# A change to a kernel

A Trainium2 kernel in Tile for eight cores. Each change is traced through the code before it is run; then its result is given, and at the end why.

## The inputs

From the reference program:

~~~python
D_MODEL = 1024
BATCH = 1
SEQ = 256
DEPTH = 1
RET_HEADS = 8
RET_QK_DIM = 64
RET_V_DIM = 128
RET_CHUNK = 128
ROPE_BASE = 10000.0
MOBA_HEADS = 8
MOBA_HEAD_DIM = 64
MOBA_BLOCK = 256
MOBA_TOPK = 3
MOBA_Q_CHUNK = 32
REL_BUCKETS = 32
REL_MAX_DIST = 2048
PEER_HEADS = 8
PEER_N_KEYS = 128
PEER_N_EXPERTS = PEER_N_KEYS * PEER_N_KEYS
PEER_QUERY_DIM = 256
PEER_TOPK = 16
PEER_TOKEN_CHUNK = 128
NORM_EPS = 1e-6
NEG_INF = -1e30
RET_QK_W = RET_HEADS * RET_QK_DIM
RET_V_W = RET_HEADS * RET_V_DIM
MOBA_W = MOBA_HEADS * MOBA_HEAD_DIM
IN_SIZES = (RET_QK_W, RET_QK_W, RET_V_W, RET_V_W, MOBA_W, MOBA_W, MOBA_W, D_MODEL, D_MODEL)
IN_WIDTH = sum(IN_SIZES)
kernel_name = "hybrid_retention_moba_peer_layer"
_drawn_inputs = setup_float32
def setup_float32(seed: int = 0) -> dict:
    key = jax.random.key(0)
    ks = jax.random.split(key, 14)
    f32 = jnp.float32
    nrm = lambda k, shape, scale: jax.random.normal(k, shape, f32) * scale
    return {
        "x": nrm(ks[0], (BATCH, SEQ, D_MODEL), 1.0),
        "mix_norm_g": 1.0 + nrm(ks[1], (DEPTH, D_MODEL), 0.1),
        "w_in": nrm(ks[2], (DEPTH, D_MODEL, IN_WIDTH), D_MODEL ** -0.5),
        "ret_w_branch": nrm(ks[3], (DEPTH, RET_V_W, D_MODEL), RET_V_W ** -0.5),
        "moba_q_gain": 1.0 + nrm(ks[4], (DEPTH, MOBA_HEAD_DIM), 0.1),
        "moba_k_gain": 1.0 + nrm(ks[5], (DEPTH, MOBA_HEAD_DIM), 0.1),
        "moba_w_branch": nrm(ks[6], (DEPTH, MOBA_W, D_MODEL), MOBA_W ** -0.5),
        "rel_bias": nrm(ks[7], (REL_BUCKETS, MOBA_HEADS), 0.5),
        "w_out": nrm(ks[8], (DEPTH, D_MODEL, D_MODEL), D_MODEL ** -0.5),
        "ffn_norm_g": 1.0 + nrm(ks[9], (DEPTH, D_MODEL), 0.1),
        "peer_w_q": nrm(ks[10], (DEPTH, D_MODEL, PEER_HEADS * PEER_QUERY_DIM), D_MODEL ** -0.5),
        "peer_sub_keys": nrm(ks[11], (DEPTH, PEER_HEADS, 2, PEER_N_KEYS, PEER_QUERY_DIM // 2), (PEER_QUERY_DIM // 2) ** -0.5),
        "peer_u": nrm(ks[12], (DEPTH, PEER_N_EXPERTS, D_MODEL), D_MODEL ** -0.5),
        "peer_v": nrm(ks[13], (DEPTH, PEER_N_EXPERTS, D_MODEL), D_MODEL ** -0.5),
    }
def setup_float32(seed=0):
    import zlib
    import numpy as np
    out = dict(_drawn_inputs(seed))
    spreads = {}
    factors = {'moba_q_gain': 6.11,
     'moba_k_gain': 5.314,
     'ffn_norm_g': 8.0,
     'peer_w_q': 3.923,
     'peer_sub_keys': 3.931,
     'peer_u': 4.33,
     'peer_v': 3.913}
    for name, (base, spread) in spreads.items():
        noise = np.random.default_rng([zlib.crc32(name.encode()), seed]).standard_normal(out[name].shape)
        drawn = base * np.exp(spread * noise) if base else spread * noise
        out[name] = __import__('jax').numpy.asarray(drawn.astype(out[name].dtype))
    for name, factor in factors.items():
        out[name] = (out[name] * factor).astype(out[name].dtype)
    return out
def setup_inputs():
    return {k: jnp.asarray(v).astype(jnp.bfloat16) for k, v in setup_float32(0).items()}
~~~

## The kernel

This version passes the check below. Lines that stand in the diff are not repeated here, as marked.

~~~python
import math
import numpy as np
import ml_dtypes
import concourse.bass as bass
import concourse.tile as tile
from concourse import mybir
DT = mybir.dt
BF, F16, F32, U32, I32 = DT.bfloat16, DT.float16, DT.float32, DT.uint32, DT.int32
AF = mybir.ActivationFunctionType
OP = mybir.AluOpType
AX = mybir.AxisListType
ALL = ("core_a", "core_b", "hbm")
GROUPS = [list(range(8))]
EPS = 1e-6
NEG = -1e30
def input_shard_spec():
    return {
        "ret_w_branch": (None, None, ALL),
        "moba_w_branch": (None, None, ALL),
        "rel_bias": (None, ALL),
        "w_out": (None, None, ALL),
        "peer_w_q": (None, None, ALL),
        "peer_sub_keys": (None, ALL, None, None, None),
        "peer_u": (None, ALL, None),
        "peer_v": (None, ALL, None),
    }
def _tables():
    bf = ml_dtypes.bfloat16
    half = 32
    inv = np.float32(10000.0) ** (-np.arange(half, dtype=np.float32) / np.float32(half))
    ang = np.arange(256, dtype=np.float32)[:, None] * inv[None, :].astype(np.float32)
    c, s = np.cos(ang), np.sin(ang)
    rope = np.stack([np.concatenate([c, c], 1), np.concatenate([-s, s], 1)], 1)
    rope = rope.reshape(2, 128, 2, 64).transpose(1, 0, 2, 3)
    lg = np.log1p(-np.exp2(-5.0 - np.arange(8, dtype=np.float64)))
    rel = np.arange(256)[None, :] - np.arange(256)[:, None]
    dec = np.where(rel >= 0, np.exp(np.maximum(rel, 0)[None] * lg[:, None, None]), 0.0)
    dec = np.concatenate([dec[:, :128, :], dec[:, 128:, 128:]], 2) / 8
    n = np.arange(256)
    nf = np.maximum(n, 1).astype(np.float32)
    large = 16 + (np.log(nf / np.float32(16)) / np.float32(math.log(2048 / 16)) * np.float32(16)).astype(np.int32)
    bucket = np.where(n < 16, n, np.minimum(large, 31))
    oh = np.zeros((33, 384), np.float32)
    for m in range(384):
        if m <= 255:
            oh[bucket[255 - m], m] = 1
# ... lines 47 to 53 stand in the diff
        oh=oh.astype(bf),
# ... lines 55 to 61 stand in the diff
    nc = tc.nc
    out = outs[0]
    tab = {k: nc.inline_tensor(v, name="tab_" + k) for k, v in _tables().items()}
    pid = nc.partition_id()
    ET = mybir.EngineType
    with (
        tc.sbuf_pool(name="big", bufs=1) as big,
        tc.sbuf_pool(name="wk", bufs=2) as wk,
        tc.sbuf_pool(name="ub", bufs=4) as ub,
        tc.psum_pool(name="tp", bufs=2) as tp,
        tc.psum_pool(name="mm", bufs=4) as mm,
        tc.psum_pool(name="pa", bufs=2) as pa,
        tc.tile_pool(name="dr", bufs=1, space=bass.MemoryType.DRAM) as dr,
        tc.manual_schedule(engines={ET.PE, ET.DVE, ET.Activation, ET.SP}),
    ):
        v, a, g, pe = nc.vector, nc.scalar, nc.gpsimd, nc.tensor
        def B(name, shape, dtype, tag=None):
            return big.tile(shape, dtype, name=name, tag=tag or name)
        def MM(name, shape=(128, 512), dtype=F32):
# ... lines 81 to 147 stand in the diff
        g.memset(ones32[:], 1.0)
        onesb = B("onesb", [128, 1], BF)
        g.memset(onesb[:], 1.0)
        nhalf = B("nhalf", [128, 2], F32)
        g.memset(nhalf[:], -0.5)
        def prsqrt(ap, add):
            g.tensor_scalar(ap, ap, add, None, OP.add)
            g.tensor_tensor(ap, ap, nhalf[:], OP.pow)
        ss = B("ss", [128, 2], F32)
# ... lines 157 to 211 stand in the diff
            for c in range(2):
# ... lines 213 to 244 stand in the diff
        for t in range(2):
            r3 = rqv[:, t, 0:128].rearrange("p (c d) -> p c d", c=2)
            v.tensor_tensor(m1[:, t], r3, rope[:, t, 0:1, :].to_broadcast([128, 2, 64]), OP.mult)
            for h in range(2):
# ... lines 249 to 257 stand in the diff
            ps = MM("psS")
# ... lines 259 to 266 stand in the diff
            nm = wk.tile([128, 1], F32, name="nm")
            v.tensor_reduce(nm[:], psS[t][:, 0:n], AX.X, OP.max, negate=True)
            z = wk.tile([128, 1], F32, name="z")
# ... lines 270 to 285 stand in the diff
            p16 = wk.tile([128, 256], F16, name="p16")
            v.tensor_scalar(p16[:, 0:n], p32s[t][:, 0:n], zs[t][:], None, OP.mult)
            p16s.append(p16)
        rs16 = B("rs16", [128, 384], F16)
        v.tensor_tensor(rs16[:], psr[:, 0:384], dec[:], OP.mult)
        pT = B("pT", [128, 3, 128], F16)
        ptp = TP("ptp", [128, 3, 128], F16)
# ... lines 293 to 318 stand in the diff
        on = B("on", [128, 2, 128], F32)
        for t in range(2):
            v.tensor_scalar(on[:, t, :], pso[t][:, 0:128], mvar[:, t, 0:1], mvar[:, t, 1:2], OP.subtract, OP.mult)
# ... lines 322 to 327 stand in the diff
            cc.remote_dma_broadcast_einops(gath_a[:], atT[:], remote_sem=cc.sems[0], repeat="R p f -> S p R f")
            cc.remote_dma_broadcast_einops(gath_r[:], grT[:], remote_sem=cc.sems[1], repeat="R p f -> S p R f")
            cc.wait_inc(cc.sems[0], 16, acquire=[gath_a[:]])
# ... lines 331 to 340 stand in the diff
        gho = B("gho", [128, 1], F32)
        pxo = TP("pxo", [128, 256], BF)
# ... lines 343 to 384 stand in the diff
        for r in range(8):
            pe.matmul(psy[:, 0:256], wr[:, r, :], gath_r[:, r, :], start=(r == 0), stop=(r == 7))
        mb_ = B("mb_", [128, 256], F32)
        ma_ = B("ma_", [128, 256], F32)
        m16 = B("m16", [128, 256], F16)
        v.scalar_tensor_tensor(mb_[:], tg[:, 1, :], 1.0, psz[:, 0:256], OP.add, OP.mult)
        v.scalar_tensor_tensor(ma_[:], tg[:, 0, :], 1.0, psy[:, 0:256], OP.add, OP.mult)
        v.tensor_tensor(m16[:], ma_[:], mb_[:], OP.add)
        gath_m = B("gath_m", [128, 8, 256], F16, "t4a")
# ... lines 394 to 400 stand in the diff
        x2 = B("x2", [128, 256], F32)
        x2h = B("x2h", [128, 256], F16)
        sq = B("sq", [128, 256], BF)
        pay = B("pay", [128, 260], DT.uint16)
        payf = pay[:, 0:256].bitcast(F16)
        v.scalar_tensor_tensor(x2[:], px[:, 0:256], 0.5, xoT[:], OP.mult, OP.add)
        a.activation(sq[:], x2[:], AF.Square, scale=1.0 / 32)
        v.scalar_tensor_tensor(payf, px[:, 0:256], gho[:], xog[:], OP.mult, OP.add)
# ... lines 409 to 431 stand in the diff
        prb2 = TP("prb2", [128, 256], F32)
        for t in range(2):
            pe.matmul(prb2[:, t * 128:(t + 1) * 128], ones32[:], diag2[:, t, :], start=True, stop=True)
# ... lines 435 to 440 stand in the diff
        def topk_a(t):
            ps = psc[t]
            top = wk.tile([128, 2, 16], F32, name="top")
            tix = wk.tile([128, 2, 16], U32, name="tix")
            tif = wk.tile([128, 2, 16], F32, name="tif")
            srs = [wk.tile([128, 128], F32, name="sr%d" % c) for c in range(2)]
            sc = [ps[:, c * 128:(c + 1) * 128] for c in range(2)]
            for c in range(2):
                v.max(top[:, c, 0:8], sc[c])
            for c in range(2):
# ... lines 451 to 456 stand in the diff
            for c in range(2):
# ... lines 458 to 463 stand in the diff
            pos = wk.tile([128, 16], U32, name="pos")
            v.max(fin[:, 0:8], cf)
            v.match_replace(cr[:], fin[:, 0:8], cf, -3e38)
            v.max(fin[:, 8:16], cr[:])
            dlt = wk.tile([128, 16], F32, name="dlt")
            th2 = wk.tile([128, 16], F32, name="th2")
# ... lines 470 to 482 stand in the diff
            v.reciprocal(ex[:], ex[:])
            v.scalar_tensor_tensor(ex[:], th2[:], 1.0, ex[:], OP.add, OP.mult, accum_out=z[:])
            v.reciprocal(z[:], z[:])
            v.tensor_scalar(pk[:, 2, :], ex[:], z[:], None, OP.mult)
            ab = wk.tile([128, 2, 16], U32, name="ab")
            abf = wk.tile([128, 2, 16], F32, name="abf")
            v.tensor_scalar(ab[:, 0, :], pos[:], 4, None, OP.logical_shift_right)
            v.tensor_scalar(ab[:, 1, :], pos[:], 15, None, OP.bitwise_and)
            v.tensor_copy(abf[:], ab[:])
            for c in range(2):
                eq = wk.tile([128, 16, 16], F32, name="eq")
                v.tensor_tensor(eq[:], abf[:, c, :, None].to_broadcast([128, 16, 16]),
                                iof[:, None, :].to_broadcast([128, 16, 16]), OP.is_equal)
                v.tensor_tensor(eq[:], eq[:], tif[:, c, None, :].to_broadcast([128, 16, 16]), OP.mult)
# ... lines 497 to 503 stand in the diff
                   pti[0:16, 0:384].rearrange("k (q s t) -> k q s t", q=3, s=8))
            with tc.collective(replica_groups=GROUPS, shared_outs=[idx[t][:].rearrange("p q t -> p (q t)")], sems=1, stream="e3%d" % t) as cc:
                cc.remote_dma_broadcast_einops(idx[t][:].rearrange("p q t -> p (q t)"), idxT[t][:].rearrange("k s q t -> k (s q t)"),
                                               remote_sem=cc.sems[0], rearrange="R k (S f) -> S (R k) f")
                cc.wait_inc(cc.sems[0], 16, acquire=[idx[t][:].rearrange("p q t -> p (q t)")])
        AT = B("AT", [128, 16, 256], F16, "t16")
        def uphase(j0, j1):
            for j in range(j0, j1):
                ps = MM("psu")
                for k in range(8):
                    pe.matmul(ps[:, 0:256], uT[:, k, j * 128:(j + 1) * 128], h2[:, k, :], start=(k == 0), stop=(k == 7))
                a.activation(AT[:, j, :], ps[:, 0:256], AF.Gelu)
        P1 = [B("P1%d" % t, [128, 128, 16], F16, "xg%d" % t) for t in range(2)]
        P2 = [B("P2%d" % t, [128, 128, 16], F16, ("x_sb", "wqT")[t]) for t in range(2)]
# ... lines 518 to 544 stand in the diff
        vv = v_sb[:].rearrange("p j (s h c) -> p j h s c", s=8, h=2)
        accs = {}
        def vphase(t, h):
            ac = pa.tile([128, 512], F32, name="ac", tag="pa")
            for j in range(16):
                pe.matmul(ac[:].rearrange("p (s c) -> p s c", s=8), HT[t][:, j, :], vv[:, j, h], start=(j == 0), stop=(j == 15))
            part = wk.tile([128, 512], BF, name="part")
            a.copy(part[:, 0:256], ac[:, 0:256])
            v.tensor_copy(part[:, 256:512], ac[:, 256:512])
            ri = wk.tile([128, 8, 64], BF, name="ri")
            with tc.collective(replica_groups=GROUPS, shared_outs=[ri[:]], sems=1, stream="e5%d%d" % (t, h)) as cc:
                cc.remote_dma_broadcast_einops(ri[:], part[:], remote_sem=cc.sems[0], rearrange="R p (S c) -> S p R c")
                cc.wait_inc(cc.sems[0], 16, acquire=[ri[:]])
            accs[t, h] = ri
        def tail(t, h):
            ri = accs[t, h]
            ps = MM("prd", (128, 64))
            pe.matmul(ps[:], x2h[:, t * 128:(t + 1) * 128], id16[:, h * 64:(h + 1) * 64], start=True, stop=False)
            for r in range(8):
                pe.matmul(ps[:], ident, ri[:, r, :], start=False, stop=(r == 7))
            red = wk.tile([128, 64], BF, name="red")
            v.tensor_copy(red[:], ps[:])
            fo = wk.tile([128, 8, 64], BF, name="fo")
            with tc.collective(replica_groups=GROUPS, shared_outs=[fo[:]], sems=1, stream="e6%d%d" % (t, h)) as cc:
# ... lines 569 to 592 stand in the diff
        vphase(1, 0)
        tail(0, 1)
        vphase(1, 1)
        tail(1, 0)
        tail(1, 1)
~~~

## The check

Each version is built for the chip and then run in the instruction-level simulator with its race detector on. The run must end, and the outputs must be finite and agree with the reference within bounds. A version can fail by a data race, a semaphore race, a deadlock, NaN or inf, wrong values, a read of memory that it has not written, or a refusal by the build. The simulator fills memory that was never written with NaN and refuses most reads of bytes that still belong to an earlier tile. Tile gives a tile its slot at its first write; tiles of one tag take their slots in the order in which the code first writes them, while other ready work may be reordered; a deadlock over slots is found when the kernel is built.

## Change 1, to the kernel above

~~~diff
--- before.py
+++ after.py
@@ -47,7 +47,6 @@
         else:
             oh[32, m] = 1
     eye = np.eye(128, dtype=np.float32)
-    io = np.tile(np.arange(128, dtype=np.float32)[None, :, None], (128, 1, 16))
     return dict(
         rope=np.ascontiguousarray(rope.astype(np.float16)),
         dec=dec.astype(np.float16),
@@ -55,7 +54,7 @@
         eye32=eye,
         eyes=np.stack([eye, eye[::-1]], 1).astype(bf),
         eye16=np.stack([eye, eye / 8], 1).astype(np.float16),
-        iot=io.astype(np.float16),
+        io16=np.tile(np.arange(128, dtype=np.float32), (128, 1)).astype(np.float16),
         iof=np.tile(np.arange(16, dtype=np.float32), (128, 1)),
     )
 def kernel(tc, ins, outs):
@@ -81,67 +80,64 @@
             return mm.tile(list(shape), dtype, name=name, tag="mm")
         def TP(name, shape, dtype):
             return tp.tile(list(shape), dtype, name=name, tag="tp")
-        eyes = B("eyes", [128, 2, 128], BF)
-        a.dma_start(eyes[:], tab["eyes"][:])
+        wrm = B("wrm", [128, 2], F32)
+        v.memset(wrm[:], 0.0)
+        a.activation(wrm[:, 1:2], wrm[:, 0:1], AF.Exp)
         x_sb = B("x_sb", [128, 2, 1024], BF)
         xv = ins["x"][0].rearrange("(a p) d -> p a d", p=128)
-        for t in range(2):
-            nc.sync.dma_start(x_sb[:, t, :], xv[:, t, :])
+        eyes = B("eyes", [128, 2, 128], BF)
+        oh = B("oh", [33, 384], BF)
         grow = B("grow", [11, 128], BF)
         v.memset(grow[:], 0.0)
-        a.dma_start(grow[0:8, :], ins["mix_norm_g"][0].rearrange("(k p) -> k p", p=128))
-        a.dma_start(grow[8:9, :], ins["ffn_norm_g"][:, bass.ds(pid * 128, 128)])
-        a.dma_start(grow[9:10, 0:64], ins["moba_q_gain"][:])
-        a.dma_start(grow[10:11, 0:64], ins["moba_k_gain"][:])
         rb = B("rb", [33, 1], BF)
         v.memset(rb[32:33, :], NEG)
-        a.dma_start(rb[0:32, :], ins["rel_bias"][:])
-        oh = B("oh", [33, 384], BF)
+        nc.sync.dma_start(x_sb[:, 0, :], xv[:, 0, :])
+        a.dma_start(eyes[:], tab["eyes"][:])
+        nc.sync.dma_start(x_sb[:, 1, :], xv[:, 1, :])
+        g.dma_start(grow[0:8, :], ins["mix_norm_g"][0].rearrange("(k p) -> k p", p=128))
+        g.dma_start(rb[0:32, :], ins["rel_bias"][:])
         a.dma_start(oh[:], tab["oh"][:])
+        g.dma_start(grow[8:9, :], ins["ffn_norm_g"][:, bass.ds(pid * 128, 128)])
+        g.dma_start(grow[9:10, 0:64], ins["moba_q_gain"][:])
+        g.dma_start(grow[10:11, 0:64], ins["moba_k_gain"][:])
         w_in = ins["w_in"][0].rearrange("(k p) n -> p k n", p=128)
         w_sb = B("w_sb", [128, 8, 832], BF, "t16")
         segs = [(3072, 64, 0), (3584, 64, 64), (4096, 64, 128), (0, 64, 192), (512, 64, 256),
                 (1024, 128, 320), (2048, 128, 448), (4608, 128, 576), (5632, 128, 704)]
-        for src, wd, dst in segs[:5]:
-            nc.sync.dma_start(w_sb[:, :, dst:dst + wd], w_in[:, :, bass.ds(pid * wd + src, wd)])
+        def load_w(lo, hi):
+            for src, wd, dst in segs[lo:hi]:
+                nc.sync.dma_start(w_sb[:, :, dst:dst + wd], w_in[:, :, bass.ds(pid * wd + src, wd)])
+        load_w(0, 5)
+        w16 = B("w16", [1, 384], BF)
+        wdram = dr.tile([1, 384], BF, name="wdram")
+        hank = B("hank", [128, 256], BF)
         eye32 = B("eye32", [128, 128], F32)
-        nc.sync.dma_start(eye32[:], tab["eye32"][:])
         rope = B("rope", [128, 2, 2, 64], F16)
-        nc.sync.dma_start(rope[:], tab["rope"][:])
         eye16 = B("eye16", [128, 2, 128], F16)
-        nc.sync.dma_start(eye16[:], tab["eye16"][:])
-        for src, wd, dst in segs[5:7]:
-            nc.sync.dma_start(w_sb[:, :, dst:dst + wd], w_in[:, :, bass.ds(pid * wd + src, wd)])
         dec = B("dec", [128, 384], F16)
-        nc.sync.dma_start(dec[:], tab["dec"][bass.ds(pid, 1)].rearrange("a p n -> p (a n)"))
-        for src, wd, dst in segs[7:]:
-            nc.sync.dma_start(w_sb[:, :, dst:dst + wd], w_in[:, :, bass.ds(pid * wd + src, wd)])
         xo = B("xo", [128, 2, 128], BF)
-        nc.sync.dma_start(xo[:], xv[:, :, bass.ds(pid * 128, 128)])
         wr = B("wr", [128, 8, 128], BF)
-        nc.sync.dma_start(wr[:], ins["ret_w_branch"][0].rearrange("(k p) n -> p k n", p=128))
         wm = B("wm", [64, 8, 128], BF)
-        nc.sync.dma_start(wm[:], ins["moba_w_branch"][0].rearrange("(k p) n -> p k n", p=64))
         keys = B("keys", [128, 2, 128], BF)
-        nc.sync.dma_start(keys[:], ins["peer_sub_keys"][0, 0].rearrange("c n d -> n c d"))
         wq = B("wq", [128, 8, 256], BF)
-        nc.sync.dma_start(wq[:], ins["peer_w_q"][0].rearrange("(k p) n -> p k n", p=128))
         wo = B("wo", [128, 8, 128], BF)
-        nc.sync.dma_start(wo[:], ins["w_out"][0].rearrange("(k p) n -> p k n", p=128))
         iof = B("iof", [128, 16], F32)
-        nc.sync.dma_start(iof[:], tab["iof"][:])
+        io16 = B("io16", [128, 128], F16)
+        iot = B("iot", [128, 128, 16], F16)
         u_in = ins["peer_u"][0].rearrange("(j p) d -> p j d", p=128)
-        u_sb = []
-        for j in range(0, 16, 2):
-            ut = ub.tile([128, 2, 1024], BF, name="u_sb")
-            nc.sync.dma_start(ut[:], u_in[:, j:j + 2, :])
-            u_sb.append(ut)
-        iot = B("iot", [128, 128, 16], F16)
-        nc.sync.dma_start(iot[:], tab["iot"][:])
+        u_sb = {}
         v_sb = B("v_sb", [128, 16, 1024], BF)
         v_in = ins["peer_v"][0].rearrange("(j p) d -> p j d", p=128)
-        for j in range(0, 16, 4):
-            nc.sync.dma_start(v_sb[:, j:j + 4, :], v_in[:, j:j + 4, :])
+        gscr = dr.tile([1, 64], F16, name="gscr")
+        ngate = [0]
+        def gate(ap):
+            n = ngate[0]
+            ngate[0] += 1
+            nc.sync.dma_start(gscr[0:1, 2 * n:2 * n + 2], ap)
+        def load_u(c):
+            ut = ub.tile([128, 2, 1024], BF, name="u_sb")
+            nc.sync.dma_start(ut[:], u_in[:, 2 * c:2 * c + 2, :])
+            u_sb[c] = ut
         ident, anti = eyes[:, 0, :], eyes[:, 1, :]
         id16, id16_8 = eye16[:, 0, :], eye16[:, 1, :]
         ones32 = B("ones32", [128, 128], F32)
@@ -157,55 +153,65 @@
         rstd = B("rstd", [128, 2], F32)
         rsh = B("rsh", [128, 2], F32)
         e2 = B("e2", [128, 2], F32)
-        for t in range(2):
+        def xsq(t):
             junk = wk.tile([128, 1024], BF, name="junk", bufs=1)
             a.activation(junk[:], x_sb[:, t, :], AF.Square, scale=1.0 / 32, accum_out=ss[:, t:t + 1])
+        xsq(0)
         xgs = [B("xg%d" % t, [128, 8, 128], F32, "xg%d" % t) for t in range(2)]
         xh = B("xh", [128, 8, 256], F16, "t4a")
         xl = B("xl", [128, 8, 256], F16, "t4b")
         pts = []
+        pg = MM("pg", (128, 16), BF)
+        gT = B("gT", [128, 16], F32)
+        gT2 = B("gT2", [128, 16], F32)
+        pe.transpose(pg[:, 0:8], grow[0:8, :], ident[0:8, 0:8])
+        v.tensor_copy(gT[:, 0:8], pg[:, 0:8])
         for t in range(2):
             pt = TP("pt", [128, 8, 128], BF)
             for k in range(8):
                 pe.transpose(pt[:, k, :], x_sb[:, t, k * 128:(k + 1) * 128], ident)
             pts.append(pt)
-            if t == 0:
-                pg = MM("pg", (128, 16), BF)
-                pe.transpose(pg[:, 0:11], grow[:], ident[0:11, 0:11])
-                gT = B("gT", [128, 16], F32)
-                v.tensor_copy(gT[:, 0:11], pg[:, 0:11])
         pw = MM("pw")
         pe.matmul(pw[0:1, 0:384], rb[:], oh[:], start=True, stop=True)
-        w16 = B("w16", [1, 384], BF)
-        wdram = dr.tile([1, 384], BF, name="wdram")
-        hank = B("hank", [128, 256], BF)
         for t in range(2):
             v.tensor_tensor(xgs[t][:], pts[t][:], gT[:, 0:8, None].to_broadcast([128, 8, 128]), OP.mult)
             a.copy(xh[:, :, t * 128:(t + 1) * 128], xgs[t][:])
-        v.tensor_copy(w16[:], pw[0:1, 0:384])
-        a.dma_start(wdram[:], w16[:])
+            if t == 0:
+                v.tensor_copy(w16[:], pw[0:1, 0:384])
+        nc.sync.dma_start(wdram[:], w16[:])
+        load_w(5, 7)
         hs_ = wdram[:]
-        a.dma_start(hank[:], bass.AP(tensor=hs_.tensor, offset=hs_.offset, ap=[[1, 128], [1, 256]]))
+        nc.sync.dma_start(hank[:], bass.AP(tensor=hs_.tensor, offset=hs_.offset, ap=[[1, 128], [1, 256]]))
+        nc.sync.dma_start(eye32[:], tab["eye32"][:])
+        nc.sync.dma_start(rope[:], tab["rope"][:])
+        nc.sync.dma_start(eye16[:], tab["eye16"][:])
+        nc.sync.dma_start(dec[:], tab["dec"][bass.ds(pid, 1)].rearrange("a p n -> p (a n)"))
+        load_w(7, 9)
+        nc.sync.dma_start(xo[:], xv[:, :, bass.ds(pid * 128, 128)])
+        nc.sync.dma_start(wr[:], ins["ret_w_branch"][0].rearrange("(k p) n -> p k n", p=128))
+        nc.sync.dma_start(wm[:], ins["moba_w_branch"][0].rearrange("(k p) n -> p k n", p=64))
+        xsq(1)
+        v.tensor_tensor(xl[:, :, 0:128], xgs[0][:], xh[:, :, 0:128], OP.subtract)
+        v.tensor_tensor(xl[:, :, 128:256], xgs[1][:], xh[:, :, 128:256], OP.subtract)
         g.tensor_scalar(rstd[:], ss[:], EPS, None, OP.add)
         g.tensor_tensor(rstd[:], rstd[:], nhalf[:], OP.pow)
-        v.tensor_tensor(xl[:, :, 0:128], xgs[0][:], xh[:, :, 0:128], OP.subtract)
-        v.tensor_tensor(xl[:, :, 128:256], xgs[1][:], xh[:, :, 128:256], OP.subtract)
-        v.tensor_scalar(rsh[:], rstd[:], 0.5, None, OP.mult)
         v.tensor_scalar(e2[:], ss[:], EPS, EPS, OP.add, OP.mult)
-        gk = B("gk", [64, 1], F32)
-        v.scalar_tensor_tensor(gk[:], gT[0:64, 9:10], 0.125, gT[0:64, 10:11], OP.mult, OP.mult)
         mv16 = B("mv16", [128, 2, 64], F16)
         qkn = B("qkn", [128, 2, 128], F32)
         hq = B("hq", [128, 2, 2], F32)
-        psA = []
-        for t in range(2):
-            ps = MM("psA")
-            psA.append(ps)
-            sl = slice(t * 128, (t + 1) * 128)
-            for k in range(8):
-                pe.matmul(ps[:, 0:192], xh[:, k, sl], w_sb[:, k, 0:192], start=(k == 0), stop=False)
-            for k in range(8):
-                pe.matmul(ps[:, 0:128], xl[:, k, sl], w_sb[:, k, 0:128], start=False, stop=(k == 7))
+        psA = [MM("psA%d" % t) for t in range(2)]
+        ts_ = [slice(t * 128, (t + 1) * 128) for t in range(2)]
+        for t in range(2):
+            for k in range(8):
+                pe.matmul(psA[t][:, 0:192], xh[:, k, ts_[t]], w_sb[:, k, 0:192], start=(k == 0), stop=False)
+        for t in range(2):
+            for k in range(8):
+                pe.matmul(psA[t][:, 0:128], xl[:, k, ts_[t]], w_sb[:, k, 0:128], start=False, stop=(k == 7))
+        pg2 = TP("pg2", (128, 16), BF)
+        pe.transpose(pg2[:, 0:11], grow[:], ident[0:11, 0:11])
+        v.tensor_copy(gT2[:, 0:11], pg2[:, 0:11])
+        gk = B("gk", [64, 1], F32)
+        v.scalar_tensor_tensor(gk[:], gT2[0:64, 9:10], 0.125, gT2[0:64, 10:11], OP.mult, OP.mult)
         for t in range(2):
             ps = psA[t]
             junk2 = wk.tile([128, 2, 64], F32, name="junk2")
@@ -213,32 +219,29 @@
                 s_ = ps[:, c * 64:(c + 1) * 64]
                 a.activation(junk2[:, c, :], s_, AF.Square, scale=0.125, accum_out=hq[:, t, c:c + 1])
             prsqrt(hq[:, t, :], e2[:, t:t + 1])
-            a.activation(mv16[:, t, :], ps[:, 128:192], AF.Copy, scale=rstd[:, t:t + 1])
             v.tensor_tensor(qkn[:, t, :].rearrange("p (c d) -> p c d", c=2),
                             ps[:, 0:128].rearrange("p (c d) -> p c d", c=2),
                             hq[:, t, :, None].to_broadcast([128, 2, 64]), OP.mult)
+        v.tensor_scalar(rsh[:], rstd[:], 0.5, None, OP.mult)
         diag = B("diag", [128, 2, 128], F32)
-        for t in range(2):
-            a.activation(diag[:, t, :], eye32[:], AF.Copy, scale=rstd[:, t:t + 1])
         rqv = B("rqv", [128, 2, 256], F16)
         th = B("th", [128, 2, 128], F32)
         s1 = B("s1", [128, 2, 128], F32)
         pq = TP("pqk", [128, 2, 256], F32)
         qT = B("qT", [64, 256], F32)
         kT = B("kT", [64, 256], F32)
-        for t in range(2):
-            ps = MM("psB")
-            sl = slice(t * 128, (t + 1) * 128)
-            for k in range(8):
-                pe.matmul(ps[:, 0:384], xh[:, k, sl], w_sb[:, k, 192:576], start=(k == 0), stop=(k == 7))
-            for c in range(2):
-                pe.transpose(pq[0:64, c, sl], qkn[:, t, c * 64:(c + 1) * 64], eye32[:])
-            if t == 1:
-                a.copy(qT[:], pq[0:64, 0, :])
-                v.tensor_scalar(kT[:], pq[0:64, 1, :], gk[:], None, OP.mult)
-            a.activation(rqv[:, t, :], ps[:, 0:256], AF.Copy, scale=rstd[:, t:t + 1])
-            a.activation(th[:, t, :], ps[:, 256:384], AF.Tanh, scale=rsh[:, t:t + 1])
-            v.scalar_tensor_tensor(s1[:, t, :], th[:, t, :], 1.0, ps[:, 256:384], OP.add, OP.mult)
+        psB = [MM("psB%d" % t) for t in range(2)]
+        for t in range(2):
+            for k in range(8):
+                pe.matmul(psB[t][:, 0:128], xh[:, k, ts_[t]], w_sb[:, k, 192:320], start=(k == 0), stop=(k == 7))
+            a.activation(rqv[:, t, 0:128], psB[t][:, 0:128], AF.Copy, scale=rstd[:, t:t + 1])
+        for t in range(2):
+            a.activation(mv16[:, t, :], psA[t][:, 128:192], AF.Copy, scale=rstd[:, t:t + 1])
+        for t in range(2):
+            for c in range(2):
+                pe.transpose(pq[0:64, c, ts_[t]], qkn[:, t, c * 64:(c + 1) * 64], eye32[:])
+        a.copy(qT[:], pq[0:64, 0, :])
+        v.tensor_scalar(kT[:], pq[0:64, 1, :], gk[:], None, OP.mult)
         m1 = B("m1", [128, 2, 2, 64], F32)
         m2 = B("m2", [128, 2, 2, 64], F32)
         rqk16 = B("rqk16", [128, 2, 2, 64], F16)
@@ -249,9 +252,8 @@
                 o_, i_ = slice(h * 32, h * 32 + 32), slice(32 - h * 32, 64 - h * 32)
                 v.tensor_tensor(m2[:, t, :, o_], r3[:, :, i_], rope[:, t, 1:2, o_].to_broadcast([128, 2, 32]), OP.mult)
         v.tensor_tensor(rqk16[:], m1[:], m2[:], OP.add)
-        prb = TP("prb", [128, 256], F32)
-        for t in range(2):
-            pe.matmul(prb[:, t * 128:(t + 1) * 128], ones32[:], diag[:, t, :], start=True, stop=True)
+        for t in range(2):
+            a.activation(diag[:, t, :], eye32[:], AF.Copy, scale=rstd[:, t:t + 1])
         psS = []
         for t in range(2):
             n = 128 * (t + 1)
@@ -259,8 +261,6 @@
             psS.append(ps)
             pe.matmul(ps[:, 0:n], qT[:, t * 128:(t + 1) * 128], kT[:, 0:n], start=True, stop=False)
             pe.matmul(ps[:, 0:n], anti, hank[:, 256 - n:256], start=False, stop=True)
-        rbc = B("rbc", [128, 256], F32)
-        p16s = []
         nms, zs, p32s = [], [], []
         for t in range(2):
             n = 128 * (t + 1)
@@ -270,16 +270,19 @@
             p32 = wk.tile([128, 256], F32, name="p32")
             a.activation(p32[:, 0:n], psS[t][:, 0:n], AF.Exp, bias=nm[:], accum_out=z[:])
             zs.append(z); p32s.append(p32)
-        a.copy(rbc[:], prb[:])
         prt = TP("prt", [128, 2, 256], F16)
         for t in range(2):
             for c in range(2):
                 pe.transpose(prt[0:64, c, t * 128:(t + 1) * 128], rqk16[:, t, c, :], id16)
         rT = B("rT", [64, 2, 256], F16)
         a.copy(rT[:], prt[0:64])
+        for t in range(2):
+            for k in range(8):
+                pe.matmul(psB[t][:, 128:384], xh[:, k, ts_[t]], w_sb[:, k, 320:576], start=(k == 0), stop=(k == 7))
         psr = MM("psr")
         pe.matmul(psr[:, 0:256], rT[:, 1, 0:128], rT[:, 0, :], start=True, stop=True)
         pe.matmul(psr[:, 256:384], rT[:, 1, 128:256], rT[:, 0, 128:256], start=True, stop=True)
+        p16s = []
         for t in range(2):
             n = 128 * (t + 1)
             v.reciprocal(zs[t][:], zs[t][:])
@@ -293,26 +296,42 @@
         for t in range(2):
             for j in range(t + 1):
                 pe.transpose(ptp[:, t + j, :], p16s[t][:, j * 128:(j + 1) * 128], id16)
-        a.copy(pT[:], ptp[:])
-        pso = []
-        for t in range(2):
-            ps = MM("pso")
-            pso.append(ps)
-            pe.matmul(ps[:, 0:128], rs16[:, t * 128:(t + 1) * 128], rqv[:, 0, 128:256], start=True, stop=(t == 0))
-            if t == 1:
-                pe.matmul(ps[:, 0:128], rs16[:, 256:384], rqv[:, 1, 128:256], start=False, stop=True)
+        v.tensor_copy(pT[:], ptp[:])
+        for t in range(2):
+            a.activation(rqv[:, t, 128:256], psB[t][:, 128:256], AF.Copy, scale=rstd[:, t:t + 1])
+        for t in range(2):
+            a.activation(th[:, t, :], psB[t][:, 256:384], AF.Tanh, scale=rsh[:, t:t + 1])
+            v.scalar_tensor_tensor(s1[:, t, :], th[:, t, :], 1.0, psB[t][:, 256:384], OP.add, OP.mult)
         po = MM("po")
         pe.matmul(po[0:64, 0:128], mv16[:, 0, :], pT[:, 0, :], start=True, stop=True)
         pe.matmul(po[0:64, 128:256], mv16[:, 0, :], pT[:, 1, :], start=True, stop=False)
         pe.matmul(po[0:64, 128:256], mv16[:, 1, :], pT[:, 2, :], start=False, stop=True)
         atT = B("atT", [64, 256], F16)
         a.copy(atT[:], po[0:64, 0:256])
+        pso = []
+        for t in range(2):
+            ps = MM("pso")
+            pso.append(ps)
+            pe.matmul(ps[:, 0:128], rs16[:, t * 128:(t + 1) * 128], rqv[:, 0, 128:256], start=True, stop=(t == 0))
+            if t == 1:
+                pe.matmul(ps[:, 0:128], rs16[:, 256:384], rqv[:, 1, 128:256], start=False, stop=True)
         mvar = B("mvar", [128, 2, 2], F32)
         for t in range(2):
             st = wk.tile([128, 6], F32, name="st")
             v.bn_stats(st[:], pso[t][:, 0:128])
             v.bn_aggr(mvar[:, t, :], st[:])
         prsqrt(mvar[:, :, 1], EPS)
+        prb = TP("prb", [128, 256], F32)
+        for t in range(2):
+            pe.matmul(prb[:, t * 128:(t + 1) * 128], ones32[:], diag[:, t, :], start=True, stop=True)
+        rbc = B("rbc", [128, 256], F32)
+        a.copy(rbc[:], prb[:])
+        psG = []
+        for c in range(2):
+            ps = MM("psG")
+            psG.append(ps)
+            for k in range(8):
+                pe.matmul(ps[:, 0:256], w_sb[:, k, 576 + c * 128:704 + c * 128], xh[:, k, :], start=(k == 0), stop=(k == 7))
         grT = B("grT", [128, 256], F16)
         pgr = TP("pgr", [128, 2, 128], F16)
         gr = B("gr", [128, 2, 128], F16)
@@ -322,6 +341,11 @@
             v.scalar_tensor_tensor(gr[:, t, :], on[:, t, :], rsh[:, t:t + 1], s1[:, t, :], OP.mult, OP.mult)
             pe.transpose(pgr[:, t, :], gr[:, t, :], id16)
         v.tensor_copy(grT[:], pgr[:].rearrange("p a b -> p (a b)"))
+        gate(grT[0:1, 0:2])
+        nc.sync.dma_start(wo[:], ins["w_out"][0].rearrange("(k p) n -> p k n", p=128))
+        nc.sync.dma_start(wq[:], ins["peer_w_q"][0].rearrange("(k p) n -> p k n", p=128))
+        nc.sync.dma_start(keys[:], ins["peer_sub_keys"][0, 0].rearrange("c n d -> n c d"))
+        load_u(0)
         gath_r = B("gath_r", [128, 8, 256], F16, "t4c")
         gath_a = B("gath_a", [64, 8, 256], F16, "t4d")
         with tc.collective(replica_groups=GROUPS, shared_outs=[gath_a[:], gath_r[:]], sems=2, stream="e1") as cc:
@@ -331,10 +355,7 @@
             cc.wait_inc(cc.sems[1], 16, acquire=[gath_r[:]])
         tg = B("tg", [128, 2, 256], F32)
         for c in range(2):
-            ps = MM("psG")
-            for k in range(8):
-                pe.matmul(ps[:, 0:256], w_sb[:, k, 576 + c * 128:704 + c * 128], xh[:, k, :], start=(k == 0), stop=(k == 7))
-            v.tensor_tensor(tg[:, c, :], ps[:, 0:256], rbc[:], OP.mult)
+            v.tensor_tensor(tg[:, c, :], psG[c][:, 0:256], rbc[:], OP.mult)
             a.activation(tg[:, c, :], tg[:, c, :], AF.Tanh, scale=0.5)
         xoT = B("xoT", [128, 256], F32)
         xog = B("xog", [128, 256], F32)
@@ -343,42 +364,14 @@
         for t in range(2):
             pe.transpose(pxo[:, t * 128:(t + 1) * 128], xo[:, t, :], ident)
         a.copy(xoT[:], pxo[:])
-        a.activation(xog[:], pxo[:], AF.Copy, scale=gT[:, 8:9])
-        v.tensor_scalar(gho[:], gT[:, 8:9], 0.5, None, OP.mult)
-        keysT = B("keysT", [128, 2, 128], BF)
-        wqT = B("wqT", [128, 2, 1024], BF)
-        wqk = B("wqk", [128, 8, 256], F16)
-        ptk = TP("ptk", [128, 2, 128], BF)
-        for c in range(2):
-            pe.transpose(ptk[:, c, :], keys[:, c, :], ident)
-        v.tensor_copy(keysT[:], ptk[:])
-        for c in range(2):
-            ptq = TP("ptq", [128, 8, 128], BF)
-            for k in range(8):
-                pe.transpose(ptq[:, k, :], wq[:, k, c * 128:(c + 1) * 128], ident)
-            (v.tensor_copy if c else a.copy)(wqT[:, c, :], ptq[:].rearrange("p k d -> p (k d)"))
-        for k2 in range(4):
-            ps = MM("pwk", (128, 2, 256))
-            for kk in range(2):
-                for c in range(2):
-                    k = k2 * 2 + kk
-                    pe.matmul(ps[:, kk, c * 128:(c + 1) * 128], wqT[:, c, k * 128:(k + 1) * 128], keysT[:, c, :],
-                              start=True, stop=True)
-            if k2 % 2:
-                v.tensor_copy(wqk[:, k2 * 2:k2 * 2 + 2, :], ps[:])
-            else:
-                a.copy(wqk[:, k2 * 2:k2 * 2 + 2, :], ps[:])
+        a.activation(xog[:], pxo[:], AF.Copy, scale=gT2[:, 8:9])
+        v.tensor_scalar(gho[:], gT2[:, 8:9], 0.5, None, OP.mult)
         uT = B("uT", [128, 8, 2048], BF)
-        def utrans(j0, j1):
-            for j in range(j0, j1):
-                ptu = TP("ptu", [128, 8, 128], BF)
-                for k in range(8):
-                    pe.transpose(ptu[:, k, :], u_sb[j // 2][:, j % 2, k * 128:(k + 1) * 128], ident)
-                if j % 2:
-                    v.tensor_copy(uT[:, :, j * 128:(j + 1) * 128], ptu[:])
-                else:
-                    a.copy(uT[:, :, j * 128:(j + 1) * 128], ptu[:])
-        utrans(0, 2)
+        def utrans(j, eng):
+            ptu = TP("ptu", [128, 8, 128], BF)
+            for k in range(8):
+                pe.transpose(ptu[:, k, :], u_sb[j // 2][:, j % 2, k * 128:(k + 1) * 128], ident)
+            (v.tensor_copy if eng is v else a.copy)(uT[:, :, j * 128:(j + 1) * 128], ptu[:])
         psy, psz = MM("psy"), MM("psz")
         for r in range(8):
             pe.matmul(psz[:, 0:256], wm[:, r, :], gath_a[:, r, :], start=(r == 0), stop=(r == 7))
@@ -394,7 +387,33 @@
         with tc.collective(replica_groups=GROUPS, shared_outs=[gath_m[:]], sems=1, stream="e2") as cc:
             cc.remote_dma_broadcast_einops(gath_m[:], m16[:], remote_sem=cc.sems[0], repeat="R p f -> S p R f")
             cc.wait_inc(cc.sems[0], 16, acquire=[gath_m[:]])
-        utrans(2, 8)
+        gate(m16[0:1, 0:2])
+        nc.sync.dma_start(iof[:], tab["iof"][:])
+        nc.sync.dma_start(io16[:], tab["io16"][:])
+        load_u(1)
+        keysT = B("keysT", [128, 2, 128], BF)
+        wqT = B("wqT", [128, 2, 1024], BF)
+        wqk = B("wqk", [128, 8, 256], F16)
+        ptk = TP("ptk", [128, 2, 128], BF)
+        for c in range(2):
+            pe.transpose(ptk[:, c, :], keys[:, c, :], ident)
+        v.tensor_copy(keysT[:], ptk[:])
+        for c in range(2):
+            ptq = TP("ptq", [128, 8, 128], BF)
+            for k in range(8):
+                pe.transpose(ptq[:, k, :], wq[:, k, c * 128:(c + 1) * 128], ident)
+            (v.tensor_copy if c else a.copy)(wqT[:, c, :], ptq[:].rearrange("p k d -> p (k d)"))
+        for k2 in range(4):
+            ps = MM("pwk", (128, 2, 256))
+            for kk in range(2):
+                for c in range(2):
+                    k = k2 * 2 + kk
+                    pe.matmul(ps[:, kk, c * 128:(c + 1) * 128], wqT[:, c, k * 128:(k + 1) * 128], keysT[:, c, :],
+                              start=True, stop=True)
+            if k2 % 2:
+                v.tensor_copy(wqk[:, k2 * 2:k2 * 2 + 2, :], ps[:])
+            else:
+                a.copy(wqk[:, k2 * 2:k2 * 2 + 2, :], ps[:])
         px = MM("px")
         for r in range(8):
             pe.matmul(px[:, 0:256], wo[:, r, :], gath_m[:, r, :], start=(r == 0), stop=(r == 7))
@@ -409,23 +428,28 @@
         pss2 = MM("pss2", (128, 2))
         for t in range(2):
             pe.matmul(pss2[:, t:t + 1], sq[:, t * 128:(t + 1) * 128], onesb[:], start=True, stop=True)
-        v.tensor_copy(pay[:, 256:260].bitcast(F32), pss2[:])
+        v.tensor_scalar(pay[:, 256:260].bitcast(F32), pss2[:], EPS / 8, None, OP.add)
         a.copy(x2h[:], x2[:])
         gx = B("gx", [128, 8, 260], DT.uint16, "t4b")
         gxf = gx[:, :, 0:256].bitcast(F16)
         with tc.collective(replica_groups=GROUPS, shared_outs=[gx[:]], sems=1, stream="e2b") as cc:
             cc.remote_dma_broadcast_einops(gx[:], pay[:], remote_sem=cc.sems[0], repeat="R p f -> S p R f")
             cc.wait_inc(cc.sems[0], 16, acquire=[gx[:]])
-        utrans(8, 16)
+        gate(x2h[0:1, 0:2])
+        for c in range(2, 5):
+            load_u(c)
+        a.activation(wrm[:, 1:2], wrm[:, 0:1], AF.Gelu)
+        for j in range(4):
+            utrans(j, v if j % 2 else a)
+        a.copy(iot[:], io16[:, :, None].to_broadcast([128, 128, 16]))
         r2 = B("r2", [128, 2], F32)
         v.tensor_reduce(r2[:], gx[:, :, 256:260].bitcast(F32).rearrange("p r t -> p t r"), AX.X, OP.add)
-        prsqrt(r2[:], EPS)
-        psc = []
-        for t in range(2):
-            ps = MM("psc")
-            psc.append(ps)
-            for k in range(8):
-                pe.matmul(ps[:, 0:256], gxf[:, k, t * 128:(t + 1) * 128], wqk[:, k, :], start=(k == 0), stop=(k == 7))
+        g.tensor_tensor(r2[:], r2[:], nhalf[:], OP.pow)
+        psc = [pa.tile([128, 512], F32, name="psc%d" % t, tag="pa") for t in range(2)]
+        def scores(t):
+            for k in range(8):
+                pe.matmul(psc[t][:, 0:256], gxf[:, k, t * 128:(t + 1) * 128], wqk[:, k, :], start=(k == 0), stop=(k == 7))
+        scores(0)
         diag2 = B("diag2", [128, 2, 128], F32, "diag")
         for t in range(2):
             a.activation(diag2[:, t, :], eye32[:], AF.Copy, scale=r2[:, t:t + 1])
@@ -435,6 +459,7 @@
         r2bc = B("r2bc", [128, 256], F16)
         a.copy(r2bc[:], prb2[:])
         h2 = B("h2", [128, 8, 256], F16, "t4c")
+        scores(1)
         idxT = [B("idxT%d" % t, [16, 8, 3, 16], F16) for t in range(2)]
         idx = [B("idx%d" % t, [128, 3, 16], F16) for t in range(2)]
         tk = [dict() for _ in range(2)]
@@ -451,6 +476,9 @@
                 v.match_replace(srs[c][:], top[:, c, 0:8], sc[c], -3e38)
             for c in range(2):
                 v.max(top[:, c, 8:16], srs[c][:])
+            if t == 0:
+                for k in range(0, 8, 2):
+                    v.tensor_tensor(h2[:, k:k + 2, :], gxf[:, k:k + 2, :], r2bc[:, None, :].to_broadcast([128, 2, 256]), OP.mult)
             cand = wk.tile([128, 16, 16], F32, name="cand")
             v.tensor_tensor(cand[:], top[:, 0, :, None].to_broadcast([128, 16, 16]),
                             top[:, 1, None, :].to_broadcast([128, 16, 16]), OP.add)
@@ -458,6 +486,9 @@
                 v.max_index(tix[:, c, 0:8], top[:, c, 0:8], sc[c])
                 v.max_index(tix[:, c, 8:16], top[:, c, 8:16], srs[c][:])
             v.tensor_copy(tif[:], tix[:])
+            tk[t].update(tif=tif, cand=cand)
+        def topk_m(t):
+            cand = tk[t]["cand"]
             cf = cand[:].rearrange("p a b -> p (a b)")
             cr = wk.tile([128, 256], F32, name="cr")
             fin = wk.tile([128, 16], F32, name="fin")
@@ -470,13 +501,13 @@
             rsc = wk.tile([128, 1], F32, name="rsc")
             v.tensor_scalar(rsc[:], r2[:, t:t + 1], 0.5, None, OP.mult)
             v.tensor_scalar(dlt[:], fin[:], fin[:, 0:1], None, OP.subtract)
-            a.activation(th2[:], dlt[:], AF.Tanh, scale=rsc[:])
             v.max_index(pos[:, 0:8], fin[:, 0:8], cf)
             v.max_index(pos[:, 8:16], fin[:, 8:16], cr[:])
-            tk[t].update(tif=tif, pos=pos, th2=th2)
+            tk[t].update(pos=pos, th2=th2, dlt=dlt, rsc=rsc)
         def topk_b(t):
             tif, pos, th2 = (tk[t][n] for n in ("tif", "pos", "th2"))
             pk = wk.tile([128, 3, 16], F32, name="pk")
+            a.activation(th2[:], tk[t]["dlt"][:], AF.Tanh, scale=tk[t]["rsc"][:])
             z = wk.tile([128, 1], F32, name="z2")
             ex = wk.tile([128, 16], F32, name="ex")
             v.tensor_scalar(ex[:], th2[:], -1.0, 1.0, OP.mult, OP.add)
@@ -497,7 +528,7 @@
                 v.tensor_reduce(pk[:, c, :], eq[:], AX.X, OP.add)
             tk[t]["pk"] = pk
         def topk_c(t):
-            pti = MM("pti")
+            pti = TP("pti", (128, 512), F32)
             for q in range(3):
                 pe.transpose(pti[0:16, q * 128:(q + 1) * 128], tk[t]["pk"][:, q, :], eye32[:])
             a.copy(idxT[t][:].rearrange("k s q t -> k q s t"),
@@ -518,27 +549,25 @@
         gs = [B("gs%d" % t, [128, 8, 16, 16], F16, ("t4d", "t4a")[t]) for t in range(2)]
         grx = [B("grx%d" % t, [128, 8, 16, 16], F16, ("wq", "grx1")[t]) for t in range(2)]
         HT = [B("HT%d" % t, [128, 16, 128], F16, ("t4c", "t4d")[t]) for t in range(2)]
-        def onehot(t, eng):
-            ib = [idx[t][:, q, None, :].to_broadcast([128, 128, 16]) for q in range(3)]
-            eng.tensor_tensor(P2[t][:], iot[:], ib[1], OP.is_equal)
-            eng.tensor_tensor(P1[t][:], iot[:], ib[0], OP.is_equal)
-            eng.tensor_tensor(P1[t][:], P1[t][:], ib[2], OP.mult)
-        def gphase(t):
+        def onehot(t, q):
+            sl = slice(q * 4, q * 4 + 4)
+            ib = [idx[t][:, n, None, sl].to_broadcast([128, 128, 4]) for n in range(3)]
+            v.tensor_tensor(P2[t][:, :, sl], iot[:, :, sl], ib[1], OP.is_equal)
+            v.tensor_tensor(P1[t][:, :, sl], iot[:, :, sl], ib[0], OP.is_equal)
+            v.tensor_tensor(P1[t][:, :, sl], P1[t][:, :, sl], ib[2], OP.mult)
+        def gphase(t, q):
             gv = gs[t][:].rearrange("p c j t -> p t (c j)")
-            for t0 in range(0, 16, 4):
-                ps = MM("psg", (128, 4, 128))
-                for q in range(4):
-                    pe.matmul(ps[:, q, :], P2[t][:, :, t0 + q], P1[t][:, :, t0 + q], start=True, stop=True)
-                if t0 % 8:
-                    v.tensor_copy(gv[:, t0:t0 + 4, :], ps[:])
-                else:
-                    a.copy(gv[:, t0:t0 + 4, :], ps[:])
+            ps = MM("psg", (128, 4, 128))
+            for i in range(4):
+                pe.matmul(ps[:, i, :], P2[t][:, :, q * 4 + i], P1[t][:, :, q * 4 + i], start=True, stop=True)
+            a.copy(gv[:, q * 4:q * 4 + 4, :], ps[:])
+        def exch4(t):
             o_, i_ = [q[t][:].rearrange("p c j t -> p c (j t)") for q in (grx, gs)]
             with tc.collective(replica_groups=GROUPS, shared_outs=[o_], sems=1, stream="e4%d" % t) as cc:
                 cc.remote_dma_broadcast_einops(o_, i_, remote_sem=cc.sems[0], rearrange="R p S f -> S p R f")
                 cc.wait_inc(cc.sems[0], 16, acquire=[o_])
-        def hphase(t):
-            for j in range(0, 16, 4):
+        def hphase(t, j0=0, j1=16):
+            for j in range(j0, j1, 4):
                 v.tensor_tensor(HT[t][:, j:j + 4, :].rearrange("p j (r t) -> p j r t", r=8),
                                 AT[:, j:j + 4, t * 128:(t + 1) * 128].rearrange("p j (r t) -> p j r t", r=8),
                                 grx[t][:, :, j:j + 4, :].rearrange("p r j t -> p j r t"), OP.mult)
@@ -569,24 +598,51 @@
                 cc.remote_dma_broadcast_einops(fo[:], red[:], remote_sem=cc.sems[0], repeat="R p c -> S p R c")
                 cc.wait_inc(cc.sems[0], 16, acquire=[fo[:]])
             nc.sync.dma_start(out[0, t * 128:(t + 1) * 128, :].rearrange("p (r h c) -> p h r c", r=8, h=2)[:, h], fo[:])
-        for k in range(0, 8, 2):
-            v.tensor_tensor(h2[:, k:k + 2, :], gxf[:, k:k + 2, :], r2bc[:, None, :].to_broadcast([128, 2, 256]), OP.mult)
         topk_a(0)
-        uphase(0, 5)
+        topk_m(0)
+        def uu(j):
+            if j + 4 < 16:
+                utrans(j + 4, a)
+            uphase(j, j + 1)
+            if j % 2 and 5 + j // 2 < 8:
+                load_u(5 + j // 2)
+            if j >= 5 and j % 1 == 0 and j - 5 < 8:
+                gate(AT[0:1, j, 0:2])
+                c = j - 5
+                nc.sync.dma_start(v_sb[:, 2 * c:2 * c + 2, :], v_in[:, 2 * c:2 * c + 2, :])
+        for j in range(4):
+            uu(j)
         topk_b(0)
-        uphase(5, 8)
+        for j in range(4, 6):
+            uu(j)
         topk_c(0)
-        uphase(8, 11)
         topk_a(1)
-        onehot(0, v)
-        uphase(11, 16)
+        for j in range(6, 8):
+            uu(j)
+        for q in range(4):
+            onehot(0, q)
+        gphase(0, 0)
+        uu(8)
+        gphase(0, 1)
+        uu(9)
+        gphase(0, 2)
+        gphase(0, 3)
+        exch4(0)
+        topk_m(1)
+        for j in range(10, 13):
+            uu(j)
+        hphase(0, 0, 12)
         topk_b(1)
+        for j in range(13, 16):
+            uu(j)
+        hphase(0, 12, 16)
         topk_c(1)
-        gphase(0)
-        onehot(1, v)
-        hphase(0)
-        gphase(1)
+        for q in range(4):
+            onehot(1, q)
         vphase(0, 0)
+        for q in range(4):
+            gphase(1, q)
+        exch4(1)
         vphase(0, 1)
         tail(0, 0)
         hphase(1)
~~~

### Trace

1. The hunks in order.
   - Tables: `iot` becomes `io16` [128,128] F16.
   - Head: adds `wrm`, moves small loads to `g.dma_start`, defers most sync loads, adds `load_w`, `gate`, `gscr` and `load_u`.
   - Front: adds `gT2` and `pg2` (tag tp), splits `xsq`, splits psA's loops, and moves wdram/hank to sync.
   - Middle: psB in two column groups; prb, psG and mv16 move.
   - Weights: the wq/keys preparation moves behind e2; `utrans(j, eng)` does one tile.
   - Statistics: EPS/8 on eight cores; psc goes to tag pa; iot is built by ACT.
   - Top-k: split into a/m/b/c, h2 inside `topk_a(0)`, pti to tp.
   - End: onehot and gphase by quarters, `exch4`, split hphase, `uu`.

2. Early sources. `v.memset(grow[:], 0.0)` writes all 11 rows, then DMAs fill rows 0:8, 8:9, 9:10 and 10:11. `pe.transpose(pg[:, 0:8], grow[0:8, :], ident[0:8, 0:8])` needs only rows 0:8, and `gT[:, 0:8]` is then read only as `gT[:, 0:8, None]`. Does a moved read still use gT columns 8 to 10? gk, xog and gho all read `gT2`, filled by `v.tensor_copy(gT2[:, 0:11], pg2[:, 0:11])`. An 11-column BF transpose zeroes a partner half-word at column 11 by the PSUM page of the Trainium skill; that column is inside the 16 and unread. The gpsimd loads are plain BF to BF.

3. Hankel row. `w16` is written from pw once t==0, sync stores it to `wdram`, and sync reads hank through a hand-made AP. Both are on one queue, and the DMA page of the Trainium skill says that a queue does not order a read after a write. The AP names `hs_.tensor`, the tile's own tensor, so Tile's access history has the dependency and makes the wait. SP blocks there, but pw needs rb, oh and, ahead of it on PE, the transposes of grow and x_sb, whose loads are issued earlier or on other queues; `load_w(0, 5)` is also ahead. No cycle.

4. mm ring, four banks. pg, pw, psA0, psA1 fill it. psB0 and psB1 need pg and pw back: the gT copy and the w16 copy free them. psS0 and psS1 need psA back; its last readers are the mv16 activations, which stand before psS in the code. psr needs a psS bank: max and Exp free both. po takes the other. pso0 and pso1 take the psr bank (freed by rs16) and a psB bank, or two psB banks, freed by th and s1, which stand before po in the code. psG0 and psG1 need two more: po is freed by the atT copy and the psB banks by s1. psy and psz follow pso's release by `on`. Every release precedes its need without a backward wait.

5. psB columns. The first group writes 0:128 with stop at k==7; the second starts at 128:384 in the same bank. `start` clears bits over the bank, not data, and the 0:128 group is finished, so nothing there accumulates later. w_sb 320:576 lands at 128:384, so v is at 128:256 and the gate at 256:384, as `rqv[:, t, 128:256]` and th/s1 read. psA's high and low groups interleave over t, but psA0 and psA1 are separate banks.

6. tp ring, two banks: pt0, pt1, pg2, pqk, prt, ptp, prb, pgr, pxo, ptk. pg2 waits for xgs0, pqk for xgs1, prt for the gT2 copy, ptp for qT and kT. kT waits for gk, which waits only for gT2. prb waits for rT, pgr for the pT copy. pti is 512 F32 = 2 KiB, one bank. All close.

7. gate. Calls: grT, m16, x2h, then AT for j=5..12, so 11; the last writes columns 20:22 of 64. Every source is F16, as gscr is. Could a gate on the in-order SP queue hold a load that its own source needs? wo, wq and keys stand behind grT, which uses none of them. load_u(1) and io16 stand behind m16, made before their readers. load_u(2..4) stand behind x2h.

8. u ring, four slots. Chunks 0..3 fill it. load_u(4) needs chunk 0, read by utrans(0) and (1), later in code but on PE with chunk 0 loaded. uu(1) loads 5 (chunk 1, read by utrans 2,3), uu(3) loads 6 (chunk 2, utrans 4,5 in uu(0), uu(1)), uu(5) loads 7 (chunk 3, utrans 6,7 in uu(2), uu(3)). uu(6) transposes tile 10 from chunk 5; uu(11) takes tile 15 from chunk 7. Since load_u(7) precedes the first AT gate in uu(5), SP never holds a needed chunk behind a later gelu. v chunks c=0..7 go at j=5..12, rows 2c to 2c+1: all 16 written.

9. Statistics and scores. Each core adds EPS/8; the sum of eight gives EPS, then gpsimd raises r2 to -0.5 from SBUF. psc0 and psc1 take the two pa banks; the first `ac` needs one back, freed after topk_a(0), and the last reader of psc1 is topk_a(1)'s `max_index`, before vphase(0,0). `a.copy(iot[:], io16[:, :, None]...)` gives iot[p,e,s]=e, 0 to 127, exact in F16.

10. h2 and HT0 share tag t4c in a one-buffer pool. h2 is written in topk_a(0), after gath_r's matmuls. `hphase(0, 0, 12)` first writes HT0, while uphase(13..15) still reads h2. Does DVE then wait for PE while PE waits for DVE? HT0 needs h2 released, so DVE waits for PE's matmuls j=13..15. These need uT (utrans(15) ran in uu(11), copied by ACT) and mm banks, freed by Gelu on ACT. On ACT before Gelu 13 stands topk_b(1)'s Tanh, from dlt and rsc of `topk_m(1)`, which DVE finished before hphase. So PE and ACT both run through 15 and DVE resumes. No cycle and no overwritten h2.

11. hphase(0,0,12) reads AT 0..11, all gelu outputs by then; (12,16) comes after uu(15). Together they write HT0's 16 rows. grx0 follows exch4(0).

12. onehot quarters: q=0..3 write columns 4q to 4q+3 of P1 and P2; `gphase(t, q)` reads exactly those. P1 takes xg slots, P2 takes x_sb and wqT, whose readers are finished. gs0 takes t4d after psz's matmuls on gath_a; gs1 takes t4a after px. HT1 takes t4d after e40 has sent gs0.

13. Top-k across t: cand, pos, th2, dlt, rsc and tif have two slots for two values of t. th2 is first written by Tanh in topk_b, before the lines that read it. topk_c(0) makes PE wait for pk, which waits for an earlier Tanh; no return edge.

14. The code opens the collectives in one order for every core: e30, e40, e31, e500, e41. Space grows only by io16 (256 bytes), gT2, wrm and similar.

15. Weighing: nothing found fails. The riskiest new access is HT0 taking h2's slot before uphase(13..15) in code; it closes because `a.activation(th2[:], tk[t]["dlt"][:], ...)` depends only on topk_m(1), so PE and ACT reach the last h2 read. Remaining doubt lies in the left-out lines and the builder's handling of the long SP order. The forecast is a pass.

Verdict before the run: it passes the check (chance of passing: 77 in 100).

### Result

The version passed the check.

## Why change 1 passed

A near version read memory that it had not written, or went out of bounds:

~~~text
concourse.bass_interp.WorkerFailure: Worker process crashed during simulation: 1 (exit code 1), 2 (exit code 1), 4 (exit code 1), 5 (exit code 1), 6 (exit code 1), 7 (exit code 1)
Worker 1 raised RuntimeError: Attempt to read data for sbuf tensor AT_676 (id: 110) accessed memory that's potentially conflicting with
- w_sb_142 (line 78, id: 12)
(The other workers' errors are in this exception's `raised`, and on stderr.)
~~~

From that version to this one:

~~~diff
--- before.py
+++ after.py
@@ -567,6 +567,6 @@
                 cc.remote_dma_broadcast_einops(o_, i_, remote_sem=cc.sems[0], rearrange="R p S f -> S p R f")
                 cc.wait_inc(cc.sems[0], 16, acquire=[o_])
-        def hphase(t):
-            for j in range(0, 16, 4):
+        def hphase(t, j0=0, j1=16):
+            for j in range(j0, j1, 4):
                 v.tensor_tensor(HT[t][:, j:j + 4, :].rearrange("p j (r t) -> p j r t", r=8),
                                 AT[:, j:j + 4, t * 128:(t + 1) * 128].rearrange("p j (r t) -> p j r t", r=8),
@@ -632,8 +632,9 @@
         for j in range(10, 13):
             uu(j)
-        hphase(0)
+        hphase(0, 0, 12)
         topk_b(1)
         for j in range(13, 16):
             uu(j)
+        hphase(0, 12, 16)
         topk_c(1)
         for q in range(4):
~~~

The place most easily broken is the first `hphase` call. `AT` shares tag "t16" with `w_sb`, and `uphase` fills it row by row: `a.activation(AT[:, j, :], ps[:, 0:256], AF.Gelu)`. The code before `hphase(0, 0, 12)` has run `uu(0)` to `uu(12)`, so rows 0 to 12 are written. With `range(j0, j1, 4)` the multiply reads rows 0 to 11 there, and `hphase(0, 12, 16)` reads rows 12 to 15 only after `uu(13)` to `uu(15)`.

The near version called `hphase(0)` at the same place. Its last trip, j=12, read rows 12 to 15, of which 13 to 15 had no writer yet in program order. Those bytes of the slot still held the input weights, which is what the message says: a read of `AT_676` in conflict with `w_sb_142`. The message does not name the instruction, but only `gate` and `hphase` read `AT`. `gate` reads the row just written, in both versions, and the two versions differ only in the `hphase` range and calls for t=0, so that trip is the refused read. The rule comes from the message and the code: a dependency is drawn only on writes earlier in the code, so where a slot still holds an earlier tile's bytes, a read placed ahead of its writer gets those bytes, and the simulator refuses most such reads.

On a chip. No chip run of this version is shown, and a pass in the simulator leaves that open.

The trace in hindsight. The forecast was right. Step 11 decided it: "hphase(0,0,12) reads AT 0..11, all gelu outputs by then; (12,16) comes after uu(15)". That is the split the near version lacked.

Step 10 holds: `topk_b(1)`'s Tanh stands before Gelu 13 on ACT and reads only dlt and rsc, which `topk_m(1)` made before `hphase(0, 0, 12)`.

Step 14's order holds too: the code calls `vphase(0, 0)` before `exch4(1)`, which gives "e30, e40, e31, e500, e41".

Step 15 ranked the HT0 slot above the AT rows; the result settles both for the simulator. Space was not summed.

To carry over. When a consumer loop is moved ahead of the end of its producer loop, count the rows written by then against the rows each moved call reads, above all where the tile reuses an earlier tile's slot.
